# A change to a kernel

A Trainium2 kernel in raw Bass. Each change is traced through the code before it is run; then its result is given, and at the end why.

## The inputs

From the reference program:

~~~python
D_MODEL = 1024
BATCH = 1
SEQ = 256
DEPTH = 2
N_MIXERS = 2
N_LAYERS_A = (DEPTH + 1) // 2
N_LAYERS_B = DEPTH // 2
FOX_HEADS = 16
FOX_HEAD_DIM = D_MODEL // FOX_HEADS
Q_BLOCK = 128
FOX_IN = 4 * D_MODEL + FOX_HEADS
RET_HEADS = 4
RET_QK_DIM = D_MODEL // RET_HEADS
RET_V_DIM = 2 * D_MODEL // RET_HEADS
RET_CHUNK = 128
RET_IN = 2 * RET_HEADS * RET_QK_DIM + 2 * RET_HEADS * RET_V_DIM
N_GROUPS = 4
EXPERTS_PER_GROUP = 8
N_EXPERTS = N_GROUPS * EXPERTS_PER_GROUP
TOP_K = 2
EXPERT_FF = D_MODEL // 2
MOE_BLOCK = 128
EPS = 1e-6
NEG_INF = -1e30
ROPE_BASE = 10000.0
F32 = jnp.float32
CTX_LEN = 256
GRID_W = 64
MLSTM_HEADS = 4
MLSTM_HEAD_DIM = D_MODEL // 8
MLSTM_WIDTH = MLSTM_HEADS * MLSTM_HEAD_DIM
MLSTM_CHUNK = 128
FORGET_BIAS = 4.0
SGU_GROUPS = 4
SGU_WIDTH = D_MODEL // 4
SGU_CHUNK = 128
CONV_WIDTH = D_MODEL // 4
CONV_K = 31
MIX_WIDTH = MLSTM_WIDTH + SGU_WIDTH + CONV_WIDTH
FFN_HIDDEN = int(math.ceil(8 * D_MODEL / 3 / 256)) * 256
Q_OFF = 0
def setup_inputs(seed=0):
    out = dict(first_inputs(seed))
    for name, value in second_inputs(seed + 1).items():
        if name != "x":
            out[name + "_2"] = value
    return out
def setup_inputs(seed=0):
    import zlib
    import numpy as np
    out = dict(_drawn_inputs(seed))
    spreads = {}
    factors = {'ret_gn_gain': 4.829,
     'norm_mix': 3.15,
     'router_group_b': 5.827,
     'router_expert_b': 5.181,
     'norm1_g_2': 5.398,
     'mlstm_g_2': 39.253,
     'sgu_ln_g_2': 8.0,
     'sgu_ln_b_2': 8.0,
     'sgu_b_2': 8.0,
     'conv_b_2': 8.0,
     'conv_ln_g_2': 50.571,
     'conv_ln_b_2': 42.326,
     'norm2_g_2': 6.537,
     'final_g_2': 8.921}
    for name, (base, spread) in spreads.items():
        noise = np.random.default_rng([zlib.crc32(name.encode()), seed]).standard_normal(out[name].shape)
        drawn = base * np.exp(spread * noise) if base else spread * noise
        out[name] = __import__('jax').numpy.asarray(drawn.astype(out[name].dtype))
    for name, factor in factors.items():
        out[name] = (out[name] * factor).astype(out[name].dtype)
    return out
~~~

## The kernel

This version passes the check below. Parts that the changes do not touch are left out, as marked.

~~~python
import contextlib
from contextlib import ExitStack
import numpy as np
import concourse.bass as bass
from concourse import mybir
F32 = mybir.dt.float32
I32 = mybir.dt.int32
F32R = mybir.dt.float32r
ALU = mybir.AluOpType
ACT = mybir.ActivationFunctionType
AX = mybir.AxisListType
MUL, ADD, SUB, MAX, MIN = ALU.mult, ALU.add, ALU.subtract, ALU.max, ALU.min
P = 128
DM = 1024
KC = DM // P
T = 256
EPS = 1e-6
NEG = -1e30
NE = 32
# ... lines 20 to 50 left out
    def up(self, key, by=1):
        self.n += by
        assert not self.final or self.value[key] == self.n, (key, self.n)
        assert self.final or key not in self.value, key
        self.value[key] = self.n
        return self.sem, by
    def at(self, key):
        return self.sem, (self.value[key] if self.final else 1)
class Turns:
    def __init__(self, items, kept):
        self.items, self.at, self.spot, self.past, self.gone = items, 0, {}, {}, {}
        self.now = [None] * len(items)
        self.held = set()
        kept.append(self)
    def rewind(self):
        self.at, self.now = 0, [None] * len(self.items)
    def next(self, key):
        while self.at in self.held:
            self.at = (self.at + 1) % len(self.items)
        i = self.at
        self.at = (i + 1) % len(self.items)
        self.past[key], self.now[i] = self.now[i], key
        self.spot[key] = i
        return self.items[i]
    def __getitem__(self, key):
        return self.items[self.spot.get(key, 0)]
    def hold(self, key):
        self.held.add(self.spot[key])
    def release(self, key):
        self.held.discard(self.spot[key])
    def free(self, key, *events):
        self.gone.setdefault(key, [])
        self.gone[key] += [v for v in events if v not in self.gone[key]]
    def freed(self, key):
        return self.gone.get(self.past[key], [])
# ... lines 86 to 88 left out
    def then_inc(self, *_):
        return self
# ... lines 91 to 97 left out
def bc(ap, shape, *axes):
    for x in axes:
        ap = ap.unsqueeze(x)
    return ap.to_broadcast(shape)
def build(nc, A):
    ctx = ExitStack()
    with ctx:
        kept, sigs, names = [], {}, [0]
        def sig(name):
            if name not in sigs:
                sigs[name] = Sig(ctx.enter_context(nc.semaphore(name)))
            return sigs[name]
# ... lines 110 to 128 left out
        banks = Turns([ctx.enter_context(nc.psum_tensor(f"bank{i}", [P, 512], F32)) for i in range(8)], kept)
# ... lines 130 to 137 left out
        eps, ones, ident = V("eps"), V("ones"), V("ident")
# ... lines 139 to 143 left out
        ev_a, ev_v = sig("gemm_out_act"), sig("gemm_out_dve")
# ... lines 145 to 189 left out
            def free(self, key, *events):
                self.gone[key] = list(events)
# ... lines 192 to 211 left out
            def next(self, key):
                self.group([key])
                return self[key]
# ... lines 215 to 223 left out
            def free(self, key, *events):
                self.gone[key] = list(events)
            def freed(self, key):
                return [v for k in self.past[key] for v in self.gone.get(k, [])]
# ... lines 228 to 246 left out
        class Gemm:
# ... lines 248 to 268 left out
            def out(self, j, o, u):
                return (self.name, j, o, u)
# ... lines 271 to 299 left out
                    dve.tensor_tensor(low.bitcast(F32R), src, high, SUB).then_inc(*lo.up(it["key"]))
# ... lines 301 to 304 left out
            def pe(self, pe):
                for it in self.items:
# ... lines 307 to 328 left out
                    for u in it["outs"]:
# ... lines 330 to 336 left out
                        for k in range(m):
# ... lines 338 to 347 left out
                            for q, (a, b) in enumerate(three):
                                stop = it["end"] and closes and k == m - 1 and q == 2 and jb["bias"] is None
                                done = pe.matmul(out, a.bitcast(F32R), b.bitcast(F32R), start=it["start"] and k == 0 and q == 0 and not halves, stop=stop)
                        if it["end"] and jb["bias"] is not None:
                            done = pe.matmul(out, jb["bias"][1], jb["bias"][0][:, it["o"]:it["o"] + n], start=False, stop=closes)
# ... lines 353 to 360 left out
            def evict(self, e, which, ev, it):
# ... lines 362 to 364 left out
                for u in it["outs"]:
                    key = self.out(it["j"], it["o"], u)
                    ps = self.bk[key][0:min(P, it["n"]), 0:jb["outs"]] if jb["moving"] else self.bk[key][:, 0:it["n"]]
# ... lines 368 to 389 left out
            def act(self, act):
                ahead = len(self.pairs.items)
                for it in self.items:
                    self.act_high(act, it["at"] + ahead)
                    yield it
                    self.evict(act, "a", ev_a, it)
            def dve(self, dve):
                ahead = len(self.pairs.items)
                for it in self.items:
                    self.dve_low(dve, it["at"] + ahead)
                    yield it
                    self.evict(dve, "v", ev_v, it)
        def job(W, K, N, x, outs, xw, moving=True, bias=None, wide=512, fill=None, back=False, **evac):
# ... lines 403 to 408 left out
        class Norm:
# ... lines 410 to 481 left out
            def done(self, c):
# ... lines 483 to 524 left out
            def act(self, act, c):
                events_wait(act, self.ready(c))
                if c >= 2:
                    act.wait_ge(*early_p.at((self.name, c - 2)))
                act.activation(self.scratch[c % 2], self.x[:, c, :], ACT.Square).then_inc(*early_a.up((self.name, c)))
            def pe(self, pe, c):
                if c == 0:
                    banks.held.add(7)
                    banks.next(self.name)
                    banks.held.discard(7)
                    banks.hold(self.name)
                    for s, k in banks.freed(self.name):
                        pe.wait_ge(*s.at(k))
                pe.wait_ge(*early_a.at((self.name, c)))
                s, k = (csum, self.name) if c == KC - 1 else (early_p, (self.name, c))
                pe.matmul(banks[self.name][:, 0:self.n], ones, self.scratch[c % 2], start=c == 0, stop=c == KC - 1).then_inc(*s.up(k))
# ... lines 541 to 545 left out
            def act(self, act, c):
                events_wait(act, self.ready(c))
                act.activation(self.scratch[c], self.x[:, c, :], ACT.Square).then_inc(*early_a.up((self.name, c)))
# ... lines 549 to 566 left out
            def pe(self, pe, c):
                if c < KC - 1:
                    return
                self.turn(pe, 0)
                banks.next(self.name)
                for s, k in banks.freed(self.name):
                    pe.wait_ge(*s.at(k))
                pe.wait_ge(*early_p.at((self.name, c - 1)))
                for a in range(2):
                    for q in (c - 1, c):
                        if q == c:
                            pe.wait_ge(*early_a.at((self.name, c)))
                        n = pe.matmul(banks[self.name][:, a:a + 1], self.scratch[q][:, a * P:(a + 1) * P], ones[:, 0:1], start=q < c, stop=q == c)
                n.then_inc(*csum.up(self.name))
# ... lines 581 to 602 left out
        class Modulation:
# ... lines 604 to 646 left out
            def act(self, act, i):
                if i == 12:
                    return
                key, L = ("mod", self.L, i), self.L
                rr = self.rows.next((L, i))
                act.wait_ge(*mod_mm.at((L, i, 1)))
                if i >= 2:
                    act.wait_ge(*mod_turn.at((L, i - 2)))
                act.activation(rr, banks[key][:, :], ACT.Copy).then_inc(*mod_row.up((L, i)))
                banks.free(key, (mod_row, (L, i)))
# ... lines 657 to 663 left out
            def dve(self, dve, i):
                if not i:
                    return
                L, key = self.L, ("turn", self.L, i - 1)
                if i == 1:
                    dve.wait_ge(*mod_set.at((L, 1)))
                b = bc(V("b_mod", 48 * L + 4 * (i - 1), 4), [P, 4, 2], 2)
                dve.wait_ge(*mod_turn.at((L, i - 1)))
                dve.tensor_tensor(self.mod[:, 4 * (i - 1):4 * i, :], banks[key][:, 0:8].rearrange("p (c v) -> p c v", v=2), b, ADD).then_inc(
                    *mod_out.up((L, i - 1)))
                banks.free(key, (mod_out, (L, i - 1)))
        class FirstNorm(Norm):
            def squares(self, e, which, half):
                for c in (4 * half + which, 4 * half + which + 2):
                    events_wait(e, self.ready(c))
                    if which:
                        e.tensor_tensor(self.sq[:, c, :], self.x[:, c, :], self.x[:, c, :], MUL).then_inc(*sq_v.up((self.name, c)))
                    else:
                        e.activation(self.sq[:, c, :], self.x[:, c, :], ACT.Square).then_inc(*sq_a.up((self.name, c)))
                if which:
                    for c in (4 * half + 1, 4 * half + 3):
                        e.wait_ge(*sq_v.at((self.name, c)))
                        e.wait_ge(*sq_a.at((self.name, c - 1)))
                        e.tensor_tensor(self.sq[:, c, :], self.sq[:, c - 1, :], self.sq[:, c, :], ADD).then_inc(*sq_v.up((self.name, c, "pair")))
# ... lines 688 to 698 left out
        def fox():
# ... lines 700 to 703 left out
            W = A["fox_w_in"][0]
            xt, tmp, rs = room("xt", KC, T), room("tmp", KC, T), room("rs", T)
            qt, kt, gt, v = room("qt", KC, T), room("kt", KC, T), room("gt", KC, T), room("v", 2, DM)
            cum, ncum, wf = room("cum", T), room("ncum", T), room("wf", KC, P)
            cum_s = room("cum_s", T)
            mod = Modulation(0, room)
# ... lines 710 to 721 left out
            X = lambda k: (xh[:, k, :], xl[:, k, :])
# ... lines 723 to 726 left out
            proj = Gemm("fox_in", room, [
# ... lines 728 to 810 left out
            def copy_in(e, i):
# ... lines 812 to 816 left out
                else:
                    e.activation(out, bank, ACT.Copy).then_inc(*x_out_a.up(("in", i)))
# ... lines 819 to 860 left out
            def out_high(act, last):
                if not last:
                    outp.act_high(act, 2)
                act.wait_ge(*av_v.at(N - 1 if last else N - 3))
                for k in chunks(last):
                    act.activation(xh[:, k, :].bitcast(F32R), ot[:, k, :], ACT.Copy).then_inc(*o_h.up(("fox", k)))
            def act(act):
# ... lines 868 to 871 left out
                act.activation(zeros.bitcast(F32R), V("zero"), ACT.Copy).then_inc(*zero_a.up("zeros"))
# ... lines 873 to 881 left out
                act.activation(rows_h.bitcast(F32R), rows, ACT.Copy).then_inc(*row_a.up("high"))
                for it in proj.act(act):
                    if it["at"] == q_end + 1:
                        act.wait_ge(*wf_in.at(64))
                        act.activation(wfh.bitcast(F32R), wf, ACT.Copy).then_inc(*fw_h.up("fox"))
                    if it["at"] == q_end + 4:
# ... lines 888 to 890 left out
                        act.activation(cum, cum, ACT.Ln, bias=ones[:, 0:1]).then_inc(*a_step.up("fox_ln"))
                events_wait(act, in_done)
                mod.setup_act(act)
                for i in range(N + 2):
# ... lines 895 to 901 left out
                    if 1 <= i <= N:
# ... lines 903 to 906 left out
                        act.activation(pt, banks[("turned", i - 1)][:, :], ACT.Copy).then_inc(*wt_a.up(i - 1))
# ... lines 908 to 917 left out
            def dve(dve):
# ... lines 919 to 932 left out
                for it in proj.dve(dve):
# ... lines 934 to 936 left out
                    if it["at"] == q_end + 4:
# ... lines 938 to 945 left out
                        dve.tensor_tensor_scan(cum, bc(ones[:, 0:1], [P, T]), ncum, 0.0, MUL, ADD).then_inc(*cum_v.up("cum"))
# ... lines 947 to 959 left out
                for i in range(N + 2):
                    if 1 <= i <= N:
# ... lines 962 to 966 left out
                        dve.tensor_tensor(s, s, bc(m[:, 4:4 + nh], [P, nh, nk], 2), MUL).then_inc(*sc_w.up(i - 1))
# ... lines 968 to 987 left out
                    if i >= 2:
# ... lines 989 to 991 left out
                        dve.tensor_tensor(ot[q0:q0 + 64, c0:c0 + nh, qb * P:(qb + 1) * P],
                                          banks[("values", i - 2)][q0:q0 + 64, 0:nh * P].rearrange("p (a t) -> p a t", a=nh),
                                          gt[q0:q0 + 64, c0:c0 + nh, qb * P:(qb + 1) * P], MUL).then_inc(*av_v.up(i - 2))
# ... lines 995 to 1010 left out
        def moe(L, before, opened, early_name, x_ready, beside, places, dense, cut):
# ... lines 1012 to 1014 left out
            xt, tmp, rs, xn = room("xt", KC, T), room("tmp", KC, T), room("rs", T), room("xn", 2, DM)
# ... lines 1016 to 1047 left out
                def up(b, k):
                    ring.load(sp, quarter("up", b, k), room, Wu[b, k * 256:(k + 1) * 256, :], 2, DM)
# ... lines 1050 to 1184 left out
            def up_act(act, b, part):
                if part < 3:
                    return
                hs = hs_b.next(K(b))
# ... lines 1189 to 1191 left out
                act.activation(hs[0:64, :], pq[K("up", b)][0:64, 0:256], ACT.Silu).then_inc(*up_a.up(K(b)))
            def up_dve(dve, b, part):
                if part < 3:
                    return
                hs = hs_b[K(b)]
                dve.wait_ge(*up_a.at(K(b)))
                dve.tensor_tensor(hs[0:64, :], hs[0:64, :], pq[K("up", b)][64:128, 0:256], MUL).then_inc(*up_v.up(K(b)))
                pq.free(K("up", b), (up_v, K(b)))
            def across_pe(pe, b):
                key, hs = K("across", b), hs_b[K(b)]
# ... lines 1202 to 1209 left out
            def across_act(act, b):
# ... lines 1211 to 1214 left out
                act.activation(ht, pq[key][:, 0:128].rearrange("p (k h s) -> p k h s", k=2, h=2), ACT.Copy).then_inc(*ac_a.up(K(b)))
# ... lines 1216 to 1258 left out
            def schedule(onehot, prepare, scatter, up, across, down, back, turns, first=0, end=NE + 2):
# ... lines 1260 to 1416 left out
            def act(act):
                events_wait(act, opened)
                norm.root(act)
                for c in range(0, KC, 2):
                    act.activation(xt[:, c, :], x[:, c, :], ACT.Copy, scale=gm[:, c:c + 1]).then_inc(*xg_a.up(K(c)))
                set_table(act, ACT.Exp)
                act.wait_ge(*lg_v.at(K("lg")))
                for i, (a, c) in enumerate(groups):
                    if i == 2:
                        act.wait_ge(*lg_v.at(K("group")))
                        act.activation(gsh, gsh, ACT.Exp).then_inc(*rt_a.up(K("group")))
                        act.wait_ge(*lg_v.at(K("pair")))
                        act.activation(ex, ex, ACT.Exp).then_inc(*rt_a.up(K("pair")))
                    act.wait_ge(*xn_p.at(K(i)))
                    act.activation(xn[:, a, c * P:(c + 4) * P], banks[K("xn", i)][:, :], ACT.Copy, scale=r_tok[:, a:a + 1]).then_inc(
                        *xn_a.up(K(i)))
                    banks.free(K("xn", i), (xn_a, K(i)))
                fs = [none, lambda q, c: prepare_out(act, q, c, True, gath_a), lambda q, b: scatter_out(act, q, b, True, dt_a),
                      lambda b, k: up_act(act, b, k), lambda b: across_act(act, b), none, none]
                turns = side["act"](act)
                run(schedule(*fs, turns, end=cut))
                run(turns)
                rest(act, fs)
            def route(dve):
                n = [0]
                def step(inst):
                    n[0] += 1
                    inst.then_inc(*v_step.up((K("route"), n[0])))
                    return n[0]
# ... lines 1446 to 1451 left out
                dve.tensor_tensor(lg_t[0:36, :], banks[K("logits")][0:36, 0:T], rs[0:36, :], MUL).then_inc(*lg_v.up(K("scaled")))
# ... lines 1453 to 1508 left out
                for a in range(2):
                    step(dve.tensor_tensor(gx[:, a, 0:NE].rearrange("p (g e) -> p g e", g=4), e2[:, 4 * a:4 * a + 4, :],
                                           bc(ohg[:, a], [P, 4, 8], 2), MUL))
# ... lines 1512 to 1522 left out
            def more_blocks(dve):
# ... lines 1524 to 1530 left out
                seq(dve.tensor_tensor_scan(pre, bc(ones[:, 0:1], [P, NE]), nb, 0.0, MUL, ADD))
                yield
                jota = bc(V("jota"), [P, NX, NE], 2)
                seq(dve.tensor_tensor(ohk, bc(pre, [P, NX, NE], 1), jota, ALU.is_gt))
# ... lines 1535 to 1537 left out
                seq(dve.tensor_tensor(ohj, bc(pre, [P, NX, NE], 1), jota, ALU.is_le))
# ... lines 1539 to 1541 left out
                seq(dve.tensor_tensor(ohk, ohj, bc(pre, [P, NX, NE], 1), MUL))
# ... lines 1543 to 1549 left out
                seq(dve.tensor_tensor(ohk, ohj, bc(iota[:, 0:NE], [P, NX, NE], 1), MUL))
# ... lines 1551 to 1559 left out
                for a in range(2):
                    seq(dve.tensor_tensor(ohk, ohj, bc(pos1[:, a], [P, NX, NE], 1), MUL))
# ... lines 1562 to 1566 left out
                    seq(dve.tensor_tensor(ohk, ohj, bc(gx[:, a, 0:NE], [P, NX, NE], 1), MUL))
# ... lines 1568 to 1571 left out
            def dve(dve):
# ... lines 1573 to 1580 left out
                for b in schedule(*fs, beside_each(turns, pieces, 5), end=cut):
# ... lines 1582 to 1596 left out
                                      x[:, 2 * i:2 * i + 2, :], ADD).then_inc(*moe_x.up(K(i)))
                    banks.free(K("acc", i), (moe_x, K(i)))
            room.close()
# ... lines 1600 to 1606 stand in the diff
            gth, gtl = room("gth", 16, T), room("gtl", 16, T)
            xh, xl = gth[:, 0:KC, :], gtl[:, 0:KC, :]
            pairs = pair_buffers(room, 4)
            W = A["ret_w_in"][0]
            tmp, rs = room("tmp", KC, T), room("rs", T)
            qt, kt, v, gt = room("qt", 4, 2, T), room("kt", 4, 2, T), room("v", 2, 2048), room("gt", 16, T)
            qf, kf = qt.rearrange("p h c t -> p (h c) t"), kt.rearrange("p h c t -> p (h c) t")
# ... lines 1614 to 1621 stand in the diff
            dec = dec.rearrange("p (h t) -> p h t", h=4)
            X = lambda k: (xh[:, k, :], xl[:, k, :])
            norm = Norm("ret", x, T, tmp, rs, x_ready)
            norm.split_to(gt[:, 0:KC, :], xh, xl, [(0, T, lambda c: g[:, c:c + 1], None)])
            proj = Gemm("ret_in", room, [
                job(W[:, 0:DM], KC, DM, X, T, norm.done, a=lambda e, j, o, n, ps: e.activation(qf[:, j, :], ps, ACT.Copy)),
# ... lines 1628 to 1634 stand in the diff
                job(A["ret_w_out"][0], 16, DM, lambda k: (gth[:, k, :], gtl[:, k, :]), T, lambda k: [(o_l, ("ret", k // 4))],
                    v=lambda e, j, o, n, ps: e.tensor_tensor(x[:, j, :], ps, x[:, j, :], ADD))], pairs)
            x_done = lambda c: [(ev_v, outp.out(0, 512 * (c // 4), c % 4))]
            early = Early("early1", x, T, [tmp[:, 0, :], tmp[:, 1, :]], x_done)
            in_done = [(ev_a, proj.out(3, 1536, 3)), (rot, ("k", 6))]
            def sp(sp):
                proj.sp(sp)
                for i in range(12):
                    mod.sp(sp, i)
                outp.sp(sp)
# ... lines 1645 to 1662 stand in the diff
            def pe(pe):
                norm.sums(pe)
                run(proj.pe(pe))
                def scores(h):
# ... lines 1667 to 1672 left out
                    for c in range(2):
                        n = pe.matmul(bank[:, T:T + P], kt[:, h, c, P:T], qt[:, h, c, P:T], start=c == 0, stop=c == 1)
                    n.then_inc(*rs_p.up(h))
# ... lines 1676 to 1681 stand in the diff
                        for s, k in banks.freed(key):
                            pe.wait_ge(*s.at(k))
                        for j in range(2):
                            o = h * 512 + (e + j) * P
                            pe.matmul(bank[:, j * T:j * T + P], v[:, 0, o:o + P], s_[:, 0:P], start=True, stop=True)
                            pe.matmul(bank[:, j * T + P:(j + 1) * T], v[:, 0, o:o + P], s_[:, P:T], start=True, stop=False)
# ... lines 1688 to 1708 stand in the diff
                norm.squares(act, 0)
                set_table(act, ACT.Sqrt)
                norm.root(act)
# ... lines 1712 to 1731 stand in the diff
                    act.activation(rs, banks[("var", h)][:, 0:T], ACT.Sqrt, bias=eps, scale=1.0 / 512).then_inc(*rn_a.up(h))
                    banks.free(("var", h), (rn_a, h))
                    act.wait_ge(*rn_v.at(h))
# ... lines 1735 to 1741 stand in the diff
                norm.squares(dve, 1)
                norm.rstd(dve)
                norm.split_dve(dve, {2: lambda: proj.dve_low(dve, 1), 4: lambda: proj.dve_low(dve, 2)})
                cosb, sinb = bc(cos, [P, 4, T], 1), bc(sin, [P, 4, T], 1)
                dve.wait_ge(*tab_in.at("tab"))
                def rotate(m, name):
                    seq = in_order(dve, rot, name)
                    a, b = m[:, :, 0, :], m[:, :, 1, :]
                    seq(dve.tensor_tensor(t4[:, 0], a, sinb, MUL))
                    seq(dve.tensor_tensor(t4[:, 1], b, sinb, MUL))
                    seq(dve.tensor_tensor(a, a, cosb, MUL))
# ... lines 1753 to 1759 stand in the diff
                            rotate(m, name)
                def scores(h):
                    s_, bank = sts.next(h), banks[("rsc", h)]
                    dve.wait_ge(*rs_p.at(h))
                    for s, k in sts.freed(h):
                        dve.wait_ge(*s.at(k))
# ... lines 1766 to 1795 stand in the diff
            return room, early.name, x_done, dict(sp=sp, pe=pe, act=act, dve=dve, pool=pool)
        gr_p, gr_a, gate_v, gate_a = sig("gate_row_mm"), sig("gate_row"), sig("gate_step"), sig("gate_act")
# ... lines 1798 to 1806 left out
        def take(pe, bk, key, whole=False):
# ... lines 1808 to 1811 left out
        def residual(L, g0, v):
            mod = mods[:, 128 * L:128 * L + 96].rearrange("p (c v) -> p c v", v=2)
            def ev(e, j, o, n, ps):
                z = xr[:, j, v * T:(v + 1) * T]
                return e.scalar_tensor_tensor(z, ps, mod[:, g0 + j, v:v + 1], z, MUL, ADD)
            return ev
        def gains(L, i, sh, v):
            mod = mods[:, 128 * L:128 * L + 96].rearrange("p (c v) -> p c v", v=2)
            gm = mods[:, 128 * L + 96:128 * L + 128].rearrange("p (i c v) -> p i c v", i=2, c=8)
            return [(0, T, lambda c: gm[:, i, c, v:v + 1], lambda c: mod[:, sh + c, v:v + 1])]
# ... lines 1822 to 1828 left out
        def mixer(L, v, get, part, room, bk, opened, npairs, wide, rate, deep, early_in=None, x_ready=None, xx=None, rs=None):
# ... lines 1830 to 1832 left out
            xs, cn, last = xr[:, :, v * T:(v + 1) * T], states[L], last_m[:, L:L + 1]
            xx = get("xx", KC, 2, T) if xx is None else xx
            xh, xl = xx[:, :, 0, :], xx[:, :, 1, :]
            yt, rs, tm = get("yt", KC, T), get("rs", T) if rs is None else rs, get("tm", KC, T)
# ... lines 1837 to 1858 left out
            qs_t, st_t, ks_t, wb_t = None, None, Turns(kss, kept), Turns(wbs, kept)
            if not states_only:
# ... lines 1861 to 1873 left out
                qs_t, st_t = Turns(qss, kept), Turns(sts, kept)
            emt, ut_ = rs[:, 0:16], rs[:, 32:48]
            W = A["w_in_2"][L]
            X = lambda k: (xh[:, k, :], xl[:, k, :])
            XN = lambda k, a: (xh[:, k, a * P:(a + 1) * P], xl[:, k, a * P:(a + 1) * P])
            bcv, bu, bq, bk_ = V("bc", 4 * L, 4), V("bu", 2 * L, 2), V("bq", 4 * L, 4), V("bk", 4 * L, 4)
# ... lines 1880 to 1882 left out
            else:
                norm = Norm(early_in or name, xs, T, yt, rs, x_ready or (lambda c: []), early=bool(early_in), bk=bk)
                norm.split_to(tm, xh, xl, gains(L, 0, 0, v))
            def biased(d, f, b):
                return lambda e, j, o, n, ps: e.activation(d[:, j, :], ps, f, bias=b[:, j:j + 1])
# ... lines 1888 to 1899 left out
            jobs = dict(
                gate=lambda: job(W[:, 2048:2064], KC, 16, X, T, norm.done, wide=256, fill=xx[:, 0],
# ... lines 1902 to 1913 left out
            proj = Gemm(f"{name}_in", room, [jobs[n]() for n in where], pairs, opened=opened, bk=bk)
# ... lines 1915 to 1949 left out
            def gate_rows_pe(pe):
                pe.wait_ge(*ev_a.at(proj.out(0, 0, 0)))
# ... lines 1952 to 1955 left out
            def conv_sum_pe(pe, which):
                bank = take(pe, bk, K("ln", which))
                pe.wait_ge(*(ln_a.at(K("sq")) if which else conv_v.at(conv_end)))
# ... lines 1959 to 2095 left out
            def gate_rows_act(act):
                for j in range(2):
                    act.wait_ge(*gr_p.at(K(j)))
                    act.activation((g_f if j else g_in)[0:8, :], bk[K("row", j)][0:8, 0:T], ACT.Copy).then_inc(*gr_a.up(K(j)))
                    bk.free(K("row", j), (gr_a, K(j)))
            def gate_logs_act(act):
# ... lines 2102 to 2105 left out
                act.activation(B, B, ACT.Ln, bias=ones[0:8, 0:1]).then_inc(*gate_a.up(K("ln")))
            def conv_ln_act(act, which):
                if not which:
                    act.wait_ge(*ln_v.at(K("centred")))
                    act.activation(cva, cvg, ACT.Square).then_inc(*ln_a.up(K("sq")))
                    return
                act.wait_ge(*ln_p.at(K(1)))
                act.activation(rs, bk[K("ln", 1)][:, 0:T], ACT.Sqrt, bias=eps, scale=1.0 / 256).then_inc(*ln_a.up(K("root")))
# ... lines 2114 to 2137 left out
            def act(act):
# ... lines 2139 to 2155 left out
                act.activation(nw.rearrange("p a c t -> p (a c) t").bitcast(F32R), bc(V("mask_z"), [P, 4, P], 1), ACT.Copy).then_inc(
# ... lines 2157 to 2162 left out
                act.activation(bks, bk_, ACT.Copy, scale=128 ** -0.5).then_inc(*bks_a.up(K()))
# ... lines 2164 to 2185 left out
                act.activation(g_f[0:8, :], rU[0:8, ::-1], ACT.Copy).then_inc(*gate_a.up(K("turned")))
                for a in range(2):
                    act.wait_ge(*kn_p.at(K(a)))
                    act.activation(kn[:, a], bk[K("kn", a)][:, :].rearrange("p (h d) -> p h d", h=4), ACT.Copy).then_inc(*kn_a.up(K(a)))
                    bk.free(K("kn", a), (kn_a, K(a)))
                    if not states_only:
                        for k in (4 + 2 * a, 5 + 2 * a):
                            act.activation(xh[:, k, :].bitcast(F32R), yt[:, k, :], ACT.Copy).then_inc(*o_h.up((name, k)))
                    yield
                for d in range(2):
# ... lines 2196 to 2198 left out
                    act.activation(ut_[:, 8 * d:8 * d + 8], bank[:, 8:16], ACT.Copy).then_inc(*gt_a.up(K(d, "u")))
# ... lines 2200 to 2218 left out
                act.activation(sq4[0], hn[:, 0, :].rearrange("p (h d) -> p h d", h=4), ACT.Square).then_inc(*hs_a.up(K(0)))
# ... lines 2220 to 2225 left out
                for a in range(2):
                    act.wait_ge(*yt_p.at(K(a)))
                    for h in range(4):
                        act.activation(yt[:, h, a * P:(a + 1) * P], bk[K("yt", a)][:, h * P:(h + 1) * P], ACT.Copy, scale=mg[:, h:h + 1]).then_inc(
# ... lines 2230 to 2233 left out
                for k in range(4):
                    act.activation(xh[:, k, :].bitcast(F32R), yt[:, k, :], ACT.Copy).then_inc(*o_h.up((name, k)))
# ... lines 2236 to 2240 left out
            def gate_chain(dve):
                def step(inst):
                    n[0] += 1
                    inst.then_inc(*gate_v.up(K(n[0])))
# ... lines 2245 to 2284 left out
                dve.tensor_copy(last[0:8, :], prev).then_inc(*lastm_v.up(K()))
# ... lines 2286 to 2289 left out
            def conv(dve):
# ... lines 2291 to 2294 left out
                dve.wait_ge(*ev_a.at(proj.out(at_["conv_g"], 0, 1)))
# ... lines 2296 to 2341 left out
            def conv_ln_dve(dve, which):
                ct, ps = cvg, bk[K("ln", which)][:, 0:T]
                if not which:
# ... lines 2345 to 2347 left out
                    n.then_inc(*ln_v.up(K("centred")))
# ... lines 2349 to 2351 left out
                dve.reciprocal(rs, rs).then_inc(*ln_v.up(K("rstd")))
                dve.wait_ge(*ln_v.at(K("rstd")))
                dve.tensor_tensor(ct, ct, bc(rs, [P, 2, T], 1), MUL).then_inc(*ln_v.up(K("scaled")))
            def sgu_dve(dve, step, cs=()):
                if step == 0:
                    dve.wait_ge(*ev_a.at(proj.out(at_["sgu_v"], 0, 1)))
# ... lines 2358 to 2363 left out
                if step == 1:
# ... lines 2365 to 2372 left out
                    dve.tensor_tensor(sv, sv, bc(lngb[:, 0, :], [P, 2, 256], 1), MUL).then_inc(*sgu_v.up(K("gain")))
                    dve.wait_ge(*sgu_v.at(K("gain")))
                    dve.tensor_tensor(sv, sv, bc(lngb[:, 1, :], [P, 2, 256], 1), ADD).then_inc(*sgu_v.up(K("shift")))
# ... lines 2376 to 2381 left out
            def decay_dve(dve, i, hp):
# ... lines 2383 to 2385 left out
                dve.tensor_tensor(dts[i % 2][:, 2 * hp:2 * hp + 2, :], bv[:, :, 0, :], bc(masks[d], [P, 2, P], 1), ADD).then_inc(*pl_v.up(K(i, hp)))
                bk.free(K("decay", i, hp), (pl_v, K(i, hp)))
            def prelude_dve(dve, i):
# ... lines 2389 to 2403 left out
                if i not in final:
# ... lines 2405 to 2410 left out
                    dve.tensor_tensor(ks, kn[:, a], bc(dt[:, :, le], [P, 4, P], 2), MUL).then_inc(*ks_v.up(K(i)))
# ... lines 2412 to 2450 left out
            def dve(dve):
# ... lines 2452 to 2528 left out
                for a in (1, 0):
                    h4 = hn[:, a, :].rearrange("p (h d) -> p h d", h=4)
                    if a:
                        dve.tensor_tensor(sq4[a], h4, h4, MUL).then_inc(*hs_v.up(K(a, "sq")))
                        dve.wait_ge(*hs_v.at(K(a, "sq")))
# ... lines 2534 to 2559 left out
        def ffn(L, v, room, lane, bk, opened, pairs, wide, x_ready, early_in=None, rs=None):
# ... lines 2561 to 2565 left out
            rs = room("rs", T) if rs is None else rs
            sg = Turns([room("sg", T) for _ in range(2)], kept)
            st, get = room.part()
            sq, tm = get("sq", KC, T), get("tm", KC, T)
# ... lines 2570 to 2577 left out
            X = lambda k: (xh[:, k, :], xl[:, k, :])
# ... lines 2579 to 2584 left out
            def up_out(e, c, ps):
                s = sg[K(c)]
                e.wait_ge(*ev_a.at(up.out(2 * (c // 2), 0, c % 2)))
# ... lines 2588 to 2609 left out
            def pe(pe):
                norm.sums(pe)
                yield
                yield
                if not v:
                    yield
                    yield from norm_turns(lambda part: None)
                for _ in up.pe(pe):
                    yield
                if early:
                    out_proj_pe(pe, down, early)
                else:
                    yield from down.pe(pe)
            def hidden_parts(e, it, which):
                if not it["end"] or it["j"] % 2 == 0:
                    return
                for u in range(2):
# ... lines 2627 to 2632 left out
                    else:
                        e.wait_ge(*ev_v.at(up.out(it["j"], 0, u)))
                        e.activation(hh[:, c, :].bitcast(F32R), s, ACT.Copy).then_inc(*ff_h.up(K(c)))
            def act(act):
                events_wait(act, opened)
                norm.squares(act, 0)
                yield
                if v:
                    up.act_high(act, 1)
                norm.root(act)
                if v:
                    up.act_high(act, 2)
                    norm.split_act(act)
                else:
                    yield
                    yield from norm_turns(lambda part: norm.split_act(act, part))
                yield
                for it in up.act_paced(act):
                    if it is None:
                        yield
                        continue
                    hidden_parts(act, it, 0)
                    yield
                if early:
                    out_proj_act(act, down, early)
                else:
                    yield from down.act_paced(act)
            def dve(dve):
                events_wait(dve, opened)
                norm.squares(dve, 1)
                if v:
                    up.dve_low(dve, 1)
                yield
                dve.wait_ge(*gm_v.at(L))
                norm.rstd(dve)
                if v:
                    norm.split_dve(dve, {4: lambda: up.dve_low(dve, 2)})
                else:
                    yield
                    yield from norm_turns(lambda part: norm.split_dve(dve, None, part))
                yield
                for it in up.dve_paced(dve):
                    if it is None:
                        yield
                        continue
                    hidden_parts(dve, it, 1)
                    yield
                if early:
                    run(down.dve(dve))
                else:
                    yield from down.dve_paced(dve)
# ... lines 2684 to 2734 left out
            def pe(pe):
                for i in range(1, 4):
                    early.turn(pe, i)
            def act(act):
                events_wait(act, opened)
                act.wait_ge(*csum.at(early.name))
                act.activation(rt, banks[early.name][:, 0:2], ACT.Sqrt, bias=eps, scale=1.0 / DM).then_inc(*root.up(early.name))
                act.wait_ge(*rstd.at(early.name))
                for i in (0, 2):
                    a, c = groups[i]
                    act.wait_ge(*tr_x.at(("out", i)))
                    act.activation(res[:, a, c * P:(c + 4) * P], banks[("out", i)][:, :], ACT.Identity, scale=rt[:, a:a + 1]).then_inc(
                        *x_out_a.up(("out", i)))
            def dve(dve):
                events_wait(dve, opened)
                dve.wait_ge(*root.at(early.name))
                dve.reciprocal(rt, rt).then_inc(*rstd.up(early.name))
                dve.wait_ge(*rstd.at(early.name))
                for i in (1, 3):
                    a, c = groups[i]
                    dve.wait_ge(*tr_x.at(("out", i)))
                    dve.tensor_scalar(res[:, a, c * P:(c + 4) * P], banks[("out", i)][:, :], rt[:, a:a + 1], None, MUL).then_inc(
                        *x_out.up(("out", i)))
# ... lines 2758 to 2762 left out
        room, early, x_done, s = fox()
        stages.append(s)
        room, x_done, s = moe(0, room, ended(x_done, early), early, x_done, context_mixer,
                              (("up", 1), ("up", 3), "across", ("down", 0)), (), NE - 2)
        stages.append(s)
        room, early, x_done, s = ret(room, x_done(0), x_done)
        stages.append(s)
        room, x_done, s = moe(1, room, ended(x_done, early), early, x_done, context_ffn,
                              (("up", 0), ("up", 1), ("up", 2), ("up", 3), "across", ("down", 0)), (("down", 1),), NE)
# ... lines 2772 to 2903 left out
~~~

## The check

Each version is built for the chip and then run in the instruction-level simulator with its race detector on. The run must end, and the outputs must be finite and agree with the reference within bounds. A version can fail by a data race, a semaphore race, a deadlock, NaN or inf, wrong values, a read of memory that it has not written, or a refusal by the build. The simulator fills memory that was never written with NaN and refuses most reads of bytes that still belong to an earlier tile.

## Change 1, to the kernel above

~~~diff
--- before.py
+++ after.py
@@ -1600,7 +1600,7 @@
             done = lambda c: [(moe_x, K(c // 2))]
             return room, done, dict(sp=sp, pe=pe, act=act, dve=dve, pool=pool)
         rot, rs_p, rs_v, rv_p, rv_a = sig("rotated"), sig("ret_score"), sig("ret_decayed"), sig("ret_value"), sig("ret_value_out")
-        rc_p, rc_v, rc_a, rn_p, rn_a, rn_v = sig("mean_mm"), sig("centred"), sig("centred_sq"), sig("var_mm"), sig("var_root"), sig("ret_gated")
+        vc_v, rv_v, rn_p, rn_a, rn_v = sig("value_centred"), sig("value_gated_ret"), sig("var_mm"), sig("var_root"), sig("ret_gated")
         tab_in = sig("ret_tab_in")
         def ret(before, opened, x_ready):
             room = Room("ret", 4, before, opened)
@@ -1614,8 +1614,8 @@
             t4 = tmp.rearrange("p (a h) t -> p a h t", a=2)
             sts = Turns([room("st", 384) for _ in range(2)], kept)
             mod = Modulation(1, room)
-            o_b = Turns([tmp[:, 0:4, :], room("o", 4, T)], kept)
-            sq = tmp[:, 4:8, :]
+            sq_b = Turns([tmp[:, 0:4, :], tmp[:, 4:8, :]], kept)
+            v_sum = room("v_sum", 4, 2)
             gn, g = V("gn"), V("norm_mix", 8, 8)
             tab = room("tab", 1536)
             cos, sin, dec = (tab[:, o:o + w] for o, w in RET_TAB.values())
@@ -1628,7 +1628,8 @@
                 job(W[:, DM:2 * DM], KC, DM, X, T, norm.done,
                     a=lambda e, j, o, n, ps: e.activation(kf[:, j, :], ps, ACT.Copy, scale=1.0 / 16)),
                 job(W[:, 2 * DM:4 * DM], KC, 2048, lambda k, a: (xh[:, k, a * P:(a + 1) * P], xl[:, k, a * P:(a + 1) * P]), (0, 1),
-                    norm.done, moving=False, a=lambda e, a, o, n, ps: e.activation(v[:, a, o:o + n], ps, ACT.Copy)),
+                    norm.done, moving=False,
+                    a=lambda e, a, o, n, ps: e.activation(v[:, a, o:o + n], ps, ACT.Copy, accum_out=v_sum[:, o // 512, a:a + 1])),
                 job(W[:, 4 * DM:6 * DM], KC, 2048, X, T, norm.done,
                     a=lambda e, j, o, n, ps: e.activation(gt[:, j, :], ps, ACT.Silu))], pairs)
             outp = Gemm("ret_out", room, [
@@ -1645,18 +1646,17 @@
             def pool(pool):
                 events_wait(pool, opened)
                 pool.dma_start(tab, A["ret_tab"]).then_inc(*tab_in.up("tab", 16))
-            def schedule(scores, values, centre, norm_, step):
+            def schedule(scores, values, gate, norm_, step):
                 scores(0)
                 values(0)
-                at = 0
                 for h in range(4):
                     if h < 3:
                         scores(h + 1)
-                    centre(h)
+                    gate(h)
                     step(3 * h)
-                    step(3 * h + 1)
                     if h < 3:
                         values(h + 1)
+                    step(3 * h + 1)
                     norm_(h)
                     step(3 * h + 2)
                 step(12)
@@ -1676,6 +1676,7 @@
                 def values(h):
                     s_ = sts[h]
                     pe.wait_ge(*rs_v.at(h))
+                    pe.wait_ge(*vc_v.at(h))
                     for e in range(0, 4, 2):
                         key = ("rv", h, e)
                         bank = banks.next(key)
@@ -1688,21 +1689,18 @@
                             n = pe.matmul(bank[:, j * T + P:(j + 1) * T], v[:, 1, o:o + P], s_[:, T:T + P], start=False, stop=True)
                         n.then_inc(*rv_p.up((h, e)))
                     sts.free(h, (rv_p, (h, 2)))
-                def column_sum(key, views):
+                def var(h):
+                    key, sq = ("var", h), sq_b[h]
                     bank = banks.next(key)
                     for s, k in banks.freed(key):
                         pe.wait_ge(*s.at(k))
-                    for i, w in enumerate(views):
-                        n = pe.matmul(bank[:, 0:T], ones, w, start=i == 0, stop=i == len(views) - 1)
-                    return n
-                def centre(h):
                     pe.wait_ge(*rv_a.at((h, 2)))
-                    column_sum(("mean", h), [o_b[h][:, e, :] for e in range(4)]).then_inc(*rc_p.up(h))
-                def var(h):
-                    pe.wait_ge(*rc_a.at(h))
-                    column_sum(("var", h), [sq[:, e, :] for e in range(4)]).then_inc(*rn_p.up(h))
+                    for i in range(4):
+                        n = pe.matmul(bank[:, 0:T], ones, sq[:, i, :], start=i == 0, stop=i == 3)
+                    n.then_inc(*rn_p.up(h))
+                    sq_b.free(h, (rn_p, h))
                 events_wait(pe, in_done)
-                schedule(scores, values, centre, var, lambda i: mod.pe(pe, i))
+                schedule(scores, values, lambda h: None, var, lambda i: mod.pe(pe, i))
                 out_proj_pe(pe, outp, early)
             def act(act):
                 events_wait(act, opened)
@@ -1712,20 +1710,15 @@
                 proj.act_high(act, 2)
                 norm.split_act(act)
                 run(proj.act(act))
-                def values(h):
-                    o_ = o_b.next(h)
-                    for s, k in o_b.freed(h):
+                def gate(h):
+                    sq = sq_b.next(h)
+                    for s, k in sq_b.freed(h):
                         act.wait_ge(*s.at(k))
                     for e in range(0, 4, 2):
                         act.wait_ge(*rv_p.at((h, e)))
-                        act.activation(o_[:, e:e + 2, :], banks[("rv", h, e)][:, :].rearrange("p (a t) -> p a t", a=2), ACT.Copy).then_inc(
+                        act.activation(sq[:, e:e + 2, :], banks[("rv", h, e)][:, :].rearrange("p (a t) -> p a t", a=2), ACT.Square).then_inc(
                             *rv_a.up((h, e)))
                         banks.free(("rv", h, e), (rv_a, (h, e)))
-                def centre(h):
-                    act.wait_ge(*rc_v.at(h))
-                    if h:
-                        act.wait_ge(*rn_p.at(h - 1))
-                    act.activation(sq, o_b[h], ACT.Square).then_inc(*rc_a.up(h))
                 def var(h):
                     hs = slice(4 * h, 4 * h + 4)
                     act.wait_ge(*rn_p.at(h))
@@ -1735,7 +1728,7 @@
                     act.activation(gth[:, hs, :].bitcast(F32R), gt[:, hs, :], ACT.Copy).then_inc(*o_h.up(("ret", h)))
                 events_wait(act, in_done)
                 mod.setup_act(act)
-                schedule(lambda h: None, values, centre, var, lambda i: mod.act(act, i))
+                schedule(lambda h: None, lambda h: None, gate, var, lambda i: mod.act(act, i))
                 out_proj_act(act, outp, early)
             def dve(dve):
                 events_wait(dve, opened)
@@ -1753,7 +1746,18 @@
                     seq(dve.tensor_tensor(b, b, cosb, MUL))
                     seq(dve.tensor_tensor(a, a, t4[:, 1], SUB))
                     seq(dve.tensor_tensor(b, b, t4[:, 0], ADD))
+                def centre(h):
+                    dve.wait_ge(*ev_a.at(proj.out(2, 512 * h, 1)))
+                    dve.tensor_scalar(v_sum[:, h, :], v_sum[:, h, :], -1.0 / 512, None, MUL).then_inc(*vc_v.up((h, "mean")))
+                    dve.wait_ge(*vc_v.at((h, "mean")))
+                    for a in range(2):
+                        z = v[:, a, 512 * h:512 * h + 512]
+                        n = dve.tensor_scalar(z, z, v_sum[:, h, a:a + 1], None, ADD)
+                    n.then_inc(*vc_v.up(h))
                 for it in proj.dve(dve):
+                    for h in range(4):
+                        if it["at"] == proj.last[2, 512 * h] + 1:
+                            centre(h)
                     for j, m, name in ((0, qt, "q"), (1, kt, "k")):
                         if it["at"] == proj.last[j, 512] + 1:
                             dve.wait_ge(*ev_a.at(proj.out(j, 512, 3)))
@@ -1766,30 +1770,26 @@
                     dve.tensor_tensor(s_[:, 0:T], bank[:, 0:T], dec[:, h, :], MUL)
                     dve.tensor_tensor(s_[:, T:T + P], bank[:, T:T + P], dec[:, h, 0:P], MUL).then_inc(*rs_v.up(h))
                     banks.free(("rsc", h), (rs_v, h))
-                def centre(h):
-                    o_, ps = o_b[h], banks[("mean", h)][:, 0:T]
-                    dve.wait_ge(*rc_p.at(h))
-                    for e in range(4):
-                        n = dve.scalar_tensor_tensor(o_[:, e, :], ps, -1.0 / 512, o_[:, e, :], MUL, ADD)
-                    n.then_inc(*rc_v.up(h))
-                    banks.free(("mean", h), (rc_v, h))
+                def gate(h):
+                    for e in range(0, 4, 2):
+                        dve.wait_ge(*rv_p.at((h, e)))
+                        for j in range(2):
+                            c = 4 * h + e + j
+                            n = dve.scalar_tensor_tensor(gt[:, c, :], banks[("rv", h, e)][:, j * T:(j + 1) * T], gn[:, c:c + 1], gt[:, c, :], MUL, MUL)
+                        n.then_inc(*rv_v.up((h, e)))
+                        banks.free(("rv", h, e), (rv_v, (h, e)))
                 def var(h):
-                    o_ = o_b[h]
                     hs = slice(4 * h, 4 * h + 4)
                     seq = in_order(dve, v_step, ("ret", h))
                     dve.wait_ge(*rn_a.at(h))
                     seq(dve.reciprocal(rs, rs))
-                    seq(dve.tensor_tensor(o_, o_, bc(rs, [P, 4, T], 1), MUL))
-                    for e in range(4):
-                        j = 4 * h + e
-                        n = dve.scalar_tensor_tensor(gt[:, j, :], o_[:, e, :], gn[:, j:j + 1], gt[:, j, :], MUL, MUL)
-                    n.then_inc(*rn_v.up(h))
-                    o_b.free(h, (rn_v, h))
+                    dve.wait_ge(*rv_v.at((h, 2)))
+                    dve.tensor_tensor(gt[:, hs, :], gt[:, hs, :], bc(rs, [P, 4, T], 1), MUL).then_inc(*rn_v.up(h))
                     dve.wait_ge(*o_h.at(("ret", h)))
                     dve.tensor_tensor(gtl[:, hs, :].bitcast(F32R), gt[:, hs, :], gth[:, hs, :], SUB).then_inc(*o_l.up(("ret", h)))
                 events_wait(dve, in_done)
                 mod.setup_dve(dve)
-                schedule(scores, lambda h: None, centre, var, lambda i: mod.dve(dve, i))
+                schedule(scores, lambda h: None, gate, var, lambda i: mod.dve(dve, i))
                 mod.gains_dve(dve)
                 run(outp.dve(dve))
             room.close()
~~~

### Trace

1. Hunks in order.
 - Signals: `rc_p, rc_v, rc_a` go; `vc_v` and `rv_v` come.
 - Buffers: `o_b` and the room tile `o` (4 x 256 fp32) go. `sq_b` alternates `tmp[:, 0:4]` and `tmp[:, 4:8]`. `v_sum` [128, 4, 2] is new.
 - The value job gains `accum_out=v_sum[:, o // 512, a:a + 1]`.
 - `schedule` puts `gate(h)` where `centre(h)` stood, and `values(h+1)` before `step(3h+1)`.
 - PE: `values` also waits `vc_v.at(h)`. The mean matmuls go; `var` sums four `sq` slices.
 - ACT: `gate` squares straight from the value banks.
 - DVE: `centre` subtracts means from `v` during the projection. `gate` multiplies the bank by `gn` and `gt` into `gt`. `var` multiplies `gt` by `rs`.

2. Does the mathematics hold? The output for channel c is a sum over s of v[s, c] times a score. Its mean over 512 channels is the same sum over the mean of v[s]. Subtracting each token's mean from `v` therefore centres the output, and `ones` times the squares with `scale=1.0 / 512` is the variance. The product is o·gn·silu(g)·rstd, formerly o·rstd·gn·silu(g). The two agree up to rounding.

3. Does each sum cover exactly one head? The value job has `wide=512`, so o = 0, 512, 1024, 1536 and n = 512. `ps` for `moving=False` is `[:, 0:n]`. Head index `o // 512` is 0..3 and a is 0 or 1, so eight distinct columns are written. `centre(h)` uses `v[:, a, 512 * h:512 * h + 512]` with `v_sum[:, h, a:a + 1]`, matching head and token block. The token sits on the partition, as a [P, 1] scalar requires. The ScalarE page gives ACTIVATE an accumulator output, and the operands are fp32.

4. Are `v` and `v_sum` ready when DVE reads them? It waits `ev_a.at(proj.out(2, 512 * h, 1))`, the second token block's eviction, and ACT is FIFO, so block 0 is done too. The scaling of `v_sum` increments `(h, "mean")`, which is waited before the scalar is read. That wait is needed, since the Trainium skill's VectorE page warns that a [P, 1] scalar can otherwise be stale. The two `v` updates touch disjoint columns, and the last increments `vc_v` for `h`. Values 1 to 8 come from DVE alone, in order. PE `values(h)` waits on that key before reading `v`.

5. Can `centre` block the projection? It runs at `proj.last[2, 512 * h] + 1`. For item L = last, DVE has already issued low parts through L+ahead. ACT evicts L after its high part for L+ahead-1, and that slot needs only PE's item L-1. Neither chain needs DVE past the wait. For h = 3 the next item is the first of job 3, so the branch is reached.

6. Does `tmp` still hold something live when ACT squares into it? The rotation's `t4` spans all of `tmp`. `in_done` contains `(rot, ("k", 6))`, the sixth and last of the printed operations: two sine products, two cosine products, one subtraction, one addition. ACT waits `in_done` before the schedule. The slots are h=0 on 0:4, h=1 on 4:8, h=2 on 0:4, h=3 on 4:8. For h=2, `freed` gives `(rn_p, 0)`, waited by ACT before overwriting; h=3 gets `(rn_p, 1)`. PE waits `rv_a.at((h, 2))`, the second square, before all four slices.

7. `Early` reuses `tmp[:, 0, :]` and `tmp[:, 1, :]` on ACT. Its writes follow `var(3)`, which waited `rn_p.at(3)`. PE finishes matmuls in order, so head 2's reads of 0:4 are over.

8. `gt` and `rs`: DVE `gate` follows `in_done`, whose `ev_a` event is the final Silu eviction. Its in-place writes reach `(h, 2)` of `rv_v`, and `var` waits on that before multiplying. `seq(dve.reciprocal(rs, rs))` must wait after issue, as its argument is already issued; the body of `in_order` is left out. ACT copies `gt` only after `rn_v.at(h)`. That increment now sits on the instruction that reads `rs`, so the next square root cannot overwrite it early. DVE waits `o_h` before the residual.

9. Banks by allocation number: rsc0=0, rv(0,0)=1, rv(0,2)=2, rsc1=3, mod0=4, rv(1,0)=5, rv(1,2)=6, mod1=7, turn0=8, var0=9, mod2=10, turn1=11, rsc2=12, mod3=13. The split of modulation work inside PE's step is left out; this count takes one row and one turn. With eight banks, var0 reuses rv(0,0), whose releases accumulate as `(rv_a, (0, 0))` and `(rv_v, (0, 0))`, because `Turns.free` appends. Both gates were issued before either engine needs var0. Mod3 reuses rv(1,0). DVE reaches `gate(1)` after `var(0)`, step 2 and `scores(2)`, all fed by PE work issued before mod3. ACT reaches it after `var(0)` and step 2.

10. A later trip: step 6 lands on rv(2,0) and needs `gate(2)`. DVE first needs var(1), step 5 and scores(3), all earlier on PE. At h=3 there is no `scores(4)` or `values(4)`, and the remaining releases run the same way. `sts` for head 2 waits `rv_p.at((0, 2))`, already issued. No cycle appears.

11. Do two engines touch one PSUM bank at once? ACT `gate` reads `banks[("rv", h, e)][:, :]` after `rv_p.at((h, e))`; DVE `gate` reads columns j·T to (j+1)·T of the same bank after the same wait. Nothing orders the two. Both are reads, so no bytes change, and PE's next write waits for both. The skill's PSUM page nevertheless says ScalarE and VectorE reads of one bank and quadrant in the same cycle collide on the chip, reads against reads included. This stays open: on silicon it is a hazard, while whether the race detector reports two reads cannot be settled from the printed lines.

12. Operands: `scalar_tensor_tensor` has one PSUM input, one SBUF input and a [P, 1] scalar, which is legal. Square goes PSUM to SBUF. `o` took 4096 bytes per partition and `v_sum` takes 32, so the room shrinks. No printed line still names `o_b`, `rc_p`, `rc_v` or `rc_a`.

13. Weighing: data order, slot reuse, mathematics and progress all close. The riskiest new access is the pair of unordered reads of `("rv", h, e)`; as to bytes it is closed by the two `banks.free` events that PE waits on. A pass is the likelier forecast, with a bank conflict as the main alternative.

Verdict before the run: it passes the check (chance of passing: 69 in 100).

### Result

The version failed with a data race.

~~~text
PsumBankConflict: PSUM bank conflict (core 0): DVE READ(bank7) and the earlier Activation READ(bank7) both use PSUM bank 7, partitions 0-31, and nothing orders them: the earlier instruction is Activation instruction #498 and engine DVE is only synchronized with Activation instructions through #495.
Prior Instruction I-21829 : ACT Activation wait:S[ret_value]>=1 out=[dt.float32@tmp_132_set:[[2048, 128], [1, 512]]] in=[dt.float32@bank7_set:[[512, 128], [1, 512]], 0, 1, 0] func=ActivationFunctionType.Square  update:S[ret_value_out]++1
Current Instruction I-25828 : DVE TensorScalarPtr wait:S[ret_value]>=1 out=[dt.float32@gt_137_set:[[4096, 128], [1, 256]]] in=[dt.float32@bank7_set:[[512, 128], [1, 256]], dt.float32@vec_2_set+40:[[1283, 128], [1, 1]], dt.float32@gt_137_set:[[4096, 128], [1, 256]]] op0=AluOpType.mult reverse0=False op1=AluOpType.mult reverse1=False apply_transpose=False is_tensor_scalar_addr=False is_scalar_tensor_tensor=True is_tensor_tensor_scan=False negate_second_output=False 
~~~

## Trying a fix

Step 11 found it: ACT #498 and DVE I-25828 read bank 7 for `("rv", 0, 0)`, both after `ret_value` 1; DVE knows ACT through #495 only. DVE `gate` needs an order after the Square, whose existing `rv_a` increment supplies one per half.

~~~diff
--- before.py
+++ after.py
@@ -1773,5 +1773,5 @@
                 def gate(h):
                     for e in range(0, 4, 2):
-                        dve.wait_ge(*rv_p.at((h, e)))
+                        dve.wait_ge(*rv_a.at((h, e)))
                         for j in range(2):
                             c = 4 * h + e + j
~~~

Each `rv_a` increment follows its Square, itself behind `rv_p`, so DVE still reads finished values and no longer overlaps ACT. The new edge could deadlock, but ACT reaches `gate(h)` needing only DVE's `var(h - 1)` and earlier steps, all before DVE's `gate(h)`. No count, tile or bank changes. The remaining risk is a later fault that the stop hid: gating, residuals or values, with the left-out modulation bank order next. Chance of passing: 83 in 100.

The patched version passed the check.

The pass confirms that ordering DVE `gate` behind ACT's Square removes the conflict; it was not run on a chip. The patch cures the fault and gives up the overlap of the two engines' reads of one value bank. The forecast that ACT needs nothing later from DVE rests in part on the left-out modulation lines; the run ended, so the new wait closed no cycle.

## Why change 1 failed

The Trainium skill's PSUM page decides: two engines may not access one bank and quadrant together, two reads included. Before change 1 only ACT read the value banks; DVE worked on the SBUF copy `o_b`, behind `rc_p`, which followed `rv_a`.

A chip would be exposed too (not run): the page reports `PSUM_COLLISION` and wrong data for overlapping ScalarE and VectorE reads. Nothing prevented the overlap, though its timing is not shown.

The trace in hindsight. Step 11 found the exact pair and the page's rule, then left it open: "whether the race detector reports two reads cannot be settled from the printed lines". The check runs a race detector, and the rule includes reads against reads, so a report should have been the forecast.

"Both are reads, so no bytes change" is true of the bank but no comfort: the page says colliding readers mostly get wrong data. Step 13 rests on that comfort: it closes the access "as to bytes" with the two `banks.free` events, which order PE's later write and never ACT against DVE.

Step 8 inferred that `seq` waits after issue from a body that is left out; that did not affect the outcome. The order of banks in step 9 stands under its stated assumption, and its allocation numbers are not physical bank numbers.

To carry over. When a change lets two of TensorE, ScalarE and VectorE access one PSUM bank in the same quadrant, look for an order between those two accesses, by a direct wait or through other engines. A shared wait on the producer, or both releases held for the next writer, does not order two reads.
